# A change to a kernel

A Trainium2 kernel in raw Bass. Each change is traced through the code before it is run; then its result is given, and at the end why.

## The inputs

From the reference program:

~~~python
D_MODEL = 1024
BATCH = 1
SEQ = 1024
DEPTH = 1
DEC_BATCH = 8
DEC_SEQ = 4
PAST_LEN = 1024
PAGE_SIZE = 128
N_HEADS = 8
HEAD_DIM = 64
KV_HEADS = 4
ATT_WIDTH = N_HEADS * HEAD_DIM
IDX_HEADS = 8
IDX_DIM = 64
TOPK_MAX = 256
Q_BLOCK = 128
HG_HEADS = 4
HG_KDIM = 128
HG_VDIM = 128
HG_KWIDTH = HG_HEADS * HG_KDIM
HG_VWIDTH = HG_HEADS * HG_VDIM
HG_CHUNK = 64
D_FF = 2816
ROPE_THETA = 10000.0
NORM_EPS = 1e-6
_SEGMENTS = (ATT_WIDTH, KV_HEADS * HEAD_DIM, KV_HEADS * HEAD_DIM,
             IDX_HEADS * IDX_DIM, IDX_DIM, IDX_HEADS,
             HG_KWIDTH, HG_KWIDTH, HG_VWIDTH, HG_VWIDTH,
             D_MODEL, D_MODEL)
IN_COLS = sum(_SEGMENTS)
kernel_name = 'hybrid_dsa_hgrn2_macaron_step'
F32 = jnp.float32
~~~

The reference program's inputs, by name, type and shape:

~~~text
x_prompt: float32 [1, 1024, 1024]
x_sample: float32 [8, 4, 1024]
cache_k: float32 [1, 80, 128, 4, 64]
cache_v: float32 [1, 80, 128, 4, 64]
cache_idx_k: float32 [1, 80, 128, 64]
state_hgrn: float32 [1, 8, 4, 128, 128]
page_table: int32 [8, 8]
hg_lower_bound: float32 [2, 512]
ffn1_norm: float32 [1, 1024]
ffn1_w_gate: float32 [1, 1024, 2816]
ffn1_w_up: float32 [1, 1024, 2816]
ffn1_w_down: float32 [1, 2816, 1024]
mix_norm: float32 [1, 1024]
w_in: float32 [1, 1024, 5704]
q_norm: float32 [1, 64]
k_norm: float32 [1, 64]
hg_norm: float32 [1, 128]
w_branch_attn: float32 [1, 512, 1024]
w_branch_hgrn: float32 [1, 512, 1024]
w_out: float32 [1, 1024, 1024]
ffn2_norm: float32 [1, 1024]
ffn2_w_gate: float32 [1, 1024, 2816]
ffn2_w_up: float32 [1, 1024, 2816]
ffn2_w_down: float32 [1, 2816, 1024]
~~~

## The kernel

This version passes the check below. Parts that the changes do not touch are left out, as marked.

~~~python
import math
from contextlib import ExitStack
import numpy as np
import concourse.bass as bass
from concourse import mybir
from concourse.bass import DynSlice
F32 = mybir.dt.float32
F32R = mybir.dt.float32r
I32 = mybir.dt.int32
ACT = mybir.ActivationFunctionType
ALU = mybir.AluOpType
AX = mybir.AxisListType
P = 128
D = 1024
KD = D // P
SEQ = 1024
TILES = SEQ // P
TT = TILES + 1
DB, DT = 8, 4
NS = DB * DT
T = SEQ + NS
CH = 352
NCH = T // CH
TP = 1152
CHW = 384
CHUNK = [(0, 384), (384, 384), (768, 288)]
FF = 2816
NFF = FF // P
PAIRS = NFF // 2
EPS = 1e-6
UNIT = 1024
class Scope:
    retired = []
    def __init__(self, nc, tag):
        self.nc, self.tag, self.stack, self.sems, self.cleared = nc, tag, ExitStack(), [], []
        self.blocks = ExitStack()
    def __enter__(self):
        self.stack.__enter__()
        return self
    def __exit__(self, *a):
        self.blocks.close()
        for sem in self.cleared:
            self.nc.release_semaphore(sem)
            Scope.retired.remove(sem)
        Scope.retired.extend(self.sems)
        return self.stack.__exit__(*a)
    def sb(self, name, shape, dt=F32, side=None, align=32):
        return self.stack.enter_context(self.nc.sbuf_tensor(f"{self.tag}_{name}", shape, dt, side=side, align_bytes=align))
    def ps(self, name, shape, dt=F32):
        return self.stack.enter_context(self.nc.psum_tensor(f"{self.tag}_{name}", shape, dt))
    def sem(self, name):
        self.sems.append(self.nc.alloc_semaphore(name=f"{self.tag}_{name}"))
        return self.sems[-1]
    def block(self):
        return self.blocks.enter_context(self.nc.Block())
    def clear_retired(self, pool):
        for sem in Scope.retired:
            pool.sem_clear(sem)
        self.cleared = list(Scope.retired)
# ... lines 60 to 63 left out
def idle_products(nc, out, ident, count):
    for _ in range(count):
        nc.tensor.matmul(out, ident[:, :], ident[:, :], start=True, stop=True)
RAW = 3
# ... lines 68 to 70 left out
class EndRoom:
    def __init__(self, scope):
        self.square_sums = scope.sb("square_sums", [P, T])
        self.root = self.square_sums[:, 0:CHW]
        self.branches = scope.sb("branches", [P, 16 * T], F32R, align=512)
        self.gain = scope.sb("end_gain", [P, KD])
        weights = self.branches[:, 0:12 * UNIT].rearrange("p (a b) -> p a b", b=UNIT)
        self.whi, self.wlo = weights[:, 0:6, :], weights[:, 6:12, :]
        a = self.branches[:, 12 * UNIT:12 * UNIT + 4 * TP].rearrange("p (a b) -> p a b", b=TP)
        self.ahi, self.alo = a[:, 0:2, :], a[:, 2:4, :]
        self.loaded, self.gain_in = scope.sem("end_loaded"), scope.sem("end_gain_in")
        self.w_hi_done, self.w_lo_done = scope.sem("end_hi_done"), scope.sem("end_lo_done")
# ... lines 83 to 95 stand in the diff
            whi = s.sb("whi", [P, 6, UNIT], F32R)
            wlo = s.sb("wlo", [P, 6, UNIT], F32R)
            ahi = s.sb("ahi", [P, 2, TP], F32R)
            alo = s.sb("alo", [P, 2, TP], F32R)
            g = s.sb("gain", [P, KD])
        act_out = s.sb("silu", [P, 2, CHW])
        prod = s.sb("prod", [P, CHW])
        room = s.sb("room", [P, (KD + 1 if given else 12) * CHW])
        small = s.sb("small", [P, 4, TT])
        gu = s.ps("gu", [P, 2, 2, 512])
        dn = s.ps("dn", [P, 4, 512])
        if x_in is not None:
            rows = [room[:, n * D:(n + 1) * D] for n in range(3)]
            gain_rows = room[:, 3 * D:4 * D]
            junk = room[:, 4 * D:4 * D + D // 2].bitcast(mybir.dt.bfloat16)
            sq = room[:, 0:2 * CHW].rearrange("p (a b) -> p a b", a=2)
            full = room[:, 2 * CHW:10 * CHW].rearrange("p (a b) -> p a b", a=KD)
            root = room[:, 11 * CHW:12 * CHW]
        else:
# ... lines 115 to 121 stand in the diff
        logged, rooted, step, scaled = s.sem("logged"), s.sem("rooted"), s.sem("step"), s.sem("scaled")
        h_hi_done, h_lo_done = s.sem("h_hi_done"), s.sem("h_lo_done")
        raw_loaded = [s.sem(f"raw_loaded{n}") for n in range(RAW)]
        if given:
            w_hi_done, w_lo_done = given.w_hi_done, given.w_lo_done
        else:
            w_hi_done, w_lo_done = s.sem("w_hi_done"), s.sem("w_lo_done")
        gu_done, silu_done, prod_done = s.sem("gu_done"), s.sem("silu_done"), s.sem("prod_done")
# ... lines 130 to 149 left out
        def width(n):
            return P if n < TILES else NS
# ... lines 152 to 162 left out
        def _(sp):
            def load(i, u, wait=True):
                if wait:
                    sp.wait_ge(w_lo_done, 6 * i + u - RAW + 1)
                if u < 4:
                    src = gate_or_up(w_gate, w_up, i, u)
                    dst = raw[:, u % RAW, :].rearrange("p (k f) -> p k f", k=KD)
                else:
                    src = wd[DynSlice(2 * i + u - 4, 1)].rearrange("a p n -> (a p) n")
                    dst = raw[:, u % RAW, :]
                sp.dma_start(dst, src).then_inc(raw_loaded[u % RAW], 16)
            if x_in is not None:
                xp = x_in[0][0].rearrange("(n p) d -> n p d", p=P)
                xs = x_in[1].rearrange("b t d -> (b t) d")
                def load_row(n):
                    if n >= 3:
                        sp.wait_ge(y_turned, 2 * n - 4)
                    sp.dma_start(rows[n % 3][0:width(n), :], xp[n] if n < TILES else xs).then_inc(row_loaded[n % 3], 16)
                load_row(0)
                sp.dma_start(ident[:, :], constants).then_inc(ident_in, 16)
# ... lines 183 to 190 left out
                load(0, 3)
                for n in range(5, TT):
                    load_row(n)
                if next_gain is not None:
                    sp.dma_start(g[:, :], next_gain).then_inc(gain_in, 16)
                load(0, 4)
                load(0, 5)
            else:
                for u in range(4, 6):
                    load(0, u)
# ... lines 201 to 206 stand in the diff
                    sp.dma_start(x_out[:, :, cols(c)], xT[:, :, cols(c)]).then_inc(x_stored, 16)
                sp.wait_ge(x_stored, 16 * NCH)
            if y_out is not None:
                yp = y_out[0][0].rearrange("(n p) d -> n p d", p=P)
                ys = y_out[1].rearrange("b t d -> (b t) d")
                for n in range(TT):
                    sp.wait_ge(low_kept, n + 1)
                    sp.wait_ge(high_kept, n + 1)
                    sp.dma_start(yp[n] if n < TILES else ys, rows_out[n % 2][0:width(n), :]).then_inc(row_stored[n % 2], 16)
                for n in range(2):
                    sp.wait_ge(row_stored[n], 16 * ((TT + 1 - n) // 2))
        @block.gpsimd
        def _(pool):
            s.clear_retired(pool)
            def lo(i, u):
                pool.wait_ge(w_hi_done, 6 * i + u + 1)
                nc.gpsimd.tensor_tensor(wlo[:, u, :], raw[:, u % RAW, :], whi[:, u, :], ALU.subtract).then_inc(w_lo_done, 1)
            pool.wait_ge(w_lo_done, 4)
# ... lines 225 to 235 left out
            if next_gain is not None:
                pool.wait_ge(w_lo_done, 6 * PAIRS)
# ... lines 238 to 249 left out
        def _(act):
# ... lines 251 to 262 left out
            def keep_x_low(n):
                act.wait_ge(x_turned, 2 * n + 1)
                nc.scalar.activation(xT[:, 0:HALF, tokens(n)], dn[:, 0, :].rearrange("p (a b) -> p a b", b=P)[:, :, 0:width(n)],
                                     ACT.Copy).then_inc(x_low_kept, 1)
            def keep_y_hi(n):
                for h in range(2):
                    act.wait_ge(y_turned, 2 * n + h + 1)
                    nc.scalar.activation(hhi[:, h * HALF:(h + 1) * HALF, tokens(n)], dn[:, 2 + h, :].rearrange(
                        "p (a b) -> p a b", b=P)[:, :, 0:width(n)], ACT.Copy).then_inc(y_hi_kept, 1)
# ... lines 272 to 288 left out
            def h_hi(e, which=(0, 1)):
# ... lines 290 to 292 left out
                for h in which:
                    act.wait_ge(scaled, 2 * (e - E0) + h + 1)
                    k = slice(h * HALF, (h + 1) * HALF)
                    nc.scalar.activation(hhi[:, k, cols(c)], full[:, k, 0:size(c)], ACT.Copy).then_inc(h_hi_done, 1)
            def hi(i, u):
                if u < 4:
                    if not isinstance(i, int) or i:
                        act.wait_ge(gu_done, QS * i)
                elif not isinstance(i, int) or i:
                    act.wait_ge(down_done, OUTS_PER * i)
                act.wait_ge(raw_loaded[u % RAW], 32 * i + 16 * (u // RAW) + 16 - (16 * (2 if u % RAW == 0 else 1) if given else 0))
                nc.scalar.activation(whi[:, u, :], raw[:, u % RAW, :], ACT.Copy).then_inc(w_hi_done, 1)
# ... lines 305 to 393 left out
        def _(dve):
            steps = [0]
            def done(ins):
                ins.then_inc(step, 1)
                steps[0] += 1
                dve.wait_ge(step, steps[0])
# ... lines 400 to 583 left out
        def _(pe):
# ... lines 585 to 616 left out
            def sums(e):
                w = size(e % NCH)
                if e >= NCH:
# ... lines 620 to 622 left out
                    nc.tensor.matmul(dn[:, 3, 0:w], ones[:, :], total_sq[:, 0:w], start=True, stop=True).then_inc(summed, 1)
# ... lines 624 to 626 left out
            def gate_up(i, q, between=None):
                c, b = q // 2, q % 2
                if c == 0:
                    pe.wait_ge(w_lo_done, 6 * i + 2 * b + 2)
# ... lines 631 to 648 left out
            def down(i, j):
                c, k = j // KD, j % KD
                if j == 0:
                    pe.wait_ge(w_lo_done, 6 * i + 6)
# ... lines 653 to 714 left out
            if y_out is not None:
                n = 0
                for j in range(OUTS_PER):
                    down(LAST, j)
                    c = j // KD
                    if c and j % KD == 1 or j == OUTS_PER - 1:
                        while n < tiles_within(c - 1 if j < OUTS_PER - 1 else c):
                            turn_back(n)
                            n += 1
HD = 64
# ... lines 725 to 739 stand in the diff
    done(nc.vector.tensor_scalar(tmp, tmp, -0.5, 1.5, ALU.mult, ALU.add))
# ... lines 741 to 753 stand in the diff
        inv = s.sb("inv", [P, 4])
        root = s.sb("root", [P, 4])
        tmp = s.sb("tmp", [P, 4])
# ... lines 757 to 763 stand in the diff
        sn = s.sb("sn", [P, TT, HD])
        proj = s.ps("proj", [P, 4, 512])
# ... lines 766 to 772 stand in the diff
        turn_done, kept_done = s.sem("turn_done"), s.sem("kept_done")
        out_stored = [s.sem(f"out_stored{n}") for n in range(4)]
        stage_stored = [s.sem(f"stage_stored{n}") for n in range(2)]
# ... lines 776 to 789 stand in the diff
            return sum(1 for x in range(m) if f(x))
        def stored_before(m, slot):
            return sum(stores(x) for x in range(m) if x % 4 == slot)
        wv = w_in[0].rearrange("(k p) f -> p k f", p=P)
# ... lines 794 to 808 stand in the diff
                sp.dma_start(idx_pages[:, at, :], cache_idx_k[0][DynSlice(page, 1)].rearrange("a s d -> (a s) d")
                             ).then_inc(idx_pages_in, 16)
            for m in range(M):
                c, n = STEPS[m]
                if m == TT:
                    sp.wait_ge(table_in, 16)
                if TT <= m < TT + DB * PAGES // 2:
                    fetch(2 * (m - TT))
# ... lines 817 to 822 stand in the diff
                if stores(m):
                    sp.wait_ge(out_done, m + 1)
                if kind(m) == "k":
                    dst = k_prompt[at] if n < TILES else k_sample
                    sp.dma_start(dst, o).then_inc(out_stored[m % 4], 16)
                elif kind(m) == "v":
                    dst = v_prompt[at] if n < TILES else v_sample
                    sp.dma_start(dst, o).then_inc(out_stored[m % 4], 16)
# ... lines 831 to 860 stand in the diff
                if m < 0 or m >= M or not turns(m):
                    return
                x = count(turns, m)
# ... lines 864 to 886 stand in the diff
                turn(m)
# ... lines 888 to 898 stand in the diff
                c, n = STEPS[m]
                act.wait_ge(turn_done, count(turns, m + 1))
# ... lines 901 to 922 stand in the diff
                    act.wait_ge(inv_done, count(normed, m + 1))
                    nc.scalar.activation(root[:, :], inv[:, :], ACT.Sqrt).then_inc(root_done, 1)
                keep(m - 4)
                if m in SPLIT_AT:
                    hi(SPLIT_AT[m])
            for m in range(M - 4, M):
                keep(m)
        @block.vector
        def _(dve):
            steps = [0]
            def done(ins):
                ins.then_inc(step, 1)
                steps[0] += 1
                dve.wait_ge(step, steps[0])
            def rope(src, n, heads):
                def over(table, a, b):
                    return table[:, n, a:b].unsqueeze(1).broadcast_to([P, heads, b - a])
                h = HD // 2
                a = ra[:, 0:heads * HD].rearrange("p (h d) -> p h d", d=HD)
                b = rb[:, 0:heads * HD].rearrange("p (h d) -> p h d", d=HD)
                done(nc.vector.tensor_tensor(a, src, over(cs, 0, HD), ALU.mult))
# ... lines 944 to 949 stand in the diff
                slot = m % 4
                x = taken[:, slot, :].rearrange("p (h d) -> p h d", d=HD)
                if normed(m):
                    dve.wait_ge(sq_done, count(normed, m + 1))
                    done(nc.vector.tensor_reduce(var[:, :], sq[:, m % 2, :].rearrange("p (h d) -> p h d", d=HD),
                                                 AX.X, ALU.add))
                    done(nc.vector.tensor_scalar(var[:, :], var[:, :], 1.0 / HD, EPS, ALU.mult, ALU.add))
                    nc.vector.reciprocal(inv[:, :], var[:, :]).then_inc(inv_done, 1)
                    dve.wait_ge(root_done, count(normed, m + 1))
                    newton_rsqrt(nc, done, root[:, :], var[:, :], tmp[:, :])
# ... lines 960 to 964 left out
                if m:
                    dve.wait_ge(out_done, m)
                if m >= 4:
                    dve.wait_ge(take_done, m + 1)
                    if turns(m - 4):
                        dve.wait_ge(turn_done, count(turns, m - 3))
                    if stores(m - 4):
                        dve.wait_ge(out_stored[slot], 16 * stored_before(m, slot))
                else:
# ... lines 974 to 986 stand in the diff
                    if kind(m) == "q":
                        o = out[:, slot, :].rearrange("p (r g d) -> p g r d", g=2, d=HD)
                        a = a.rearrange("p (g r) d -> p g r d", g=2)
                        b = b.rearrange("p (g r) d -> p g r d", g=2)
                    else:
                        o = out[:, slot, :].rearrange("p (h d) -> p h d", d=HD)
                    nc.vector.tensor_tensor(o, a, b, ALU.add).then_inc(out_done, 1)
SLABS = TILES - 2 + 1
# ... lines 995 to 998 left out
SW = PAST + DT
PADB = P + DT
# ... lines 1001 to 1008 left out
class FirstWeights:
    def __init__(self, scope):
        self.raw = scope.sb("sel_raw", [P, 2, UNIT], side="right", align=512)
        self.whi = scope.sb("sel_whi", [P, 2, UNIT], F32R, side="right", align=512)
        self.wlo = scope.sb("sel_wlo", [P, 2, UNIT], F32R, side="right", align=512)
        self.loaded = [scope.sem(f"sel_loaded{n}") for n in range(2)]
        self.hi_done, self.lo_done = scope.sem("sel_hi_done"), scope.sem("sel_lo_done")
    def load(self, engine, w_in, col, u):
        engine.dma_start(self.raw[:, u, :].rearrange("p (k f) -> p k f", k=KD),
                         w_in[0].rearrange("(k p) f -> p k f", p=P)[:, :, DynSlice(col, P)]).then_inc(self.loaded[u], 16)
def index_scores(nc, scores, qiT_d, kiT_d, wi_d, pages, pages_in, same_token, new_floor, ident, first, weights):
    with Scope(nc, "idx") as s:
# ... lines 1021 to 1033 left out
        k_raw, wide = relu_room[:, 0:T], relu_room[:, T:T + DB * PADB]
# ... lines 1035 to 1038 left out
        turned = s.ps("turned", [P, 2, 512])
# ... lines 1040 to 1044 left out
        loads = [s.sem("q_new_in"), s.sem("kiT_in"), s.sem("w_in"), s.sem("w_rows_in"), s.sem("sel_in"), s.sem("floor_in")]
        q_new_in, kiT_in, w_in, w_rows_in, sel_in, floor_in = loads
# ... lines 1047 to 1054 left out
        def split_lo(pool, t):
# ... lines 1056 to 1059 left out
            nc.gpsimd.tensor_tensor(q, q_raw[HD:P, :, :], q, ALU.subtract).then_inc(q_lo_done, 1)
            pool.wait_ge(q_lo_done, t - 1)
        @block.sync
        def _(sp):
            sp.dma_start(q_new[:, :, :], qiT_d[:, :, SEQ:T].rearrange("b p t -> p b t")).then_inc(q_new_in, 16)
            sp.dma_start(k_raw, kiT_d[0]).then_inc(kiT_in, 16)
            sp.dma_start(w[:, :, :], wi_d[0:SEQ].rearrange("(n p) h -> p n h", p=P)).then_inc(w_in, 16)
            for h in range(4):
                sp.dma_start(w_rows[NS * h:NS * (h + 1), :], wi_d[SEQ:T, 2 * h:2 * h + 2]).then_inc(w_rows_in, 16)
# ... lines 1069 to 1081 left out
        def _(pool):
            s.clear_retired(pool)
            pool.wait_ge(k_hi_done, 1)
            nc.gpsimd.tensor_tensor(k_lo[:, :], k_raw, k_hi[:, :], ALU.subtract).then_inc(k_lo_done, 1)
            for u in range(2):
                pool.wait_ge(first.hi_done, u + 1)
# ... lines 1088 to 1242 left out
SECTIONS = [("silu", 1608, 2, 0), ("silu", 3144, 2, 4), ("forget", 2120, 2, 8), ("gate", 3656, 8, 16)]
FEATS = 32
def select_keys_and_project(nc, scores, masks, hhi, hlo, w_in, feat_d, table, pages, pages_in, cache_k, first):
    with Scope(nc, "sel") as s:
        raw, whi, wlo = first.raw, first.whi, first.wlo
        stage = s.sb("stage", [P, 2, 2, T])
        over = s.sb("over", [P, SW], mybir.dt.bfloat16)
        equal = s.sb("equal", [P, SW], mybir.dt.bfloat16)
        rank = s.sb("rank", [P, SW])
        count = s.sb("count", [P, SLABS])
# ... lines 1253 to 1258 left out
        proj = s.ps("proj", [P, 2, NCH, 512])
        w_loaded, w_hi_done, w_lo_done = first.loaded, first.hi_done, first.lo_done
        bits_set = s.sem("bits_set")
        proj_done, proj_read, kept_done = s.sem("proj_done"), s.sem("proj_read"), s.sem("kept_done")
        stage_stored = [s.sem(f"stage_stored{n}") for n in range(2)]
        step, passes = s.sem("step"), s.sem("passes")
# ... lines 1265 to 1280 left out
        def _(sp):
            def body(n, i, pair, at_first):
                kind, col, _, at = SECTIONS[n]
# ... lines 1284 to 1321 left out
        def _(act):
            def hi(u, pair):
                act.wait_ge(w_loaded[u], 16 * pair + 16)
                nc.scalar.activation(whi[:, u, :], raw[:, u, :], ACT.Copy).then_inc(w_hi_done, 1)
            def body(n, i, pair, at_first, last=False):
                kind, _, _, at = SECTIONS[n]
# ... lines 1328 to 1352 left out
        def _(dve):
# ... lines 1354 to 1363 left out
            def done(ins, at=None):
                ins.then_inc(step, 1)
                steps[0] += 1
                dve.wait_ge(step, steps[0] if at is None else at)
# ... lines 1368 to 1394 left out
def attention(nc, mixed_d, masks, pages, first_pages_in, table, qT_d, kT_d, v_prompt, v_sample, cache_k, cache_v, causal, own,
# ... lines 1396 to 1399 left out
    with Scope(nc, "att") as s:
# ... lines 1401 to 1412 left out
        wide = s.sb("wide", [P, DB * PADB])
# ... lines 1414 to 1429 left out
        turned = s.ps("turned", [P, 2, 512])
# ... lines 1431 to 1453 left out
        def room(a):
# ... lines 1455 to 1475 left out
        def _(pool):
# ... lines 1477 to 1486 left out
            for G in range(2):
                pool.wait_ge(loaded[f"k{G}"], 32)
                hi, lo = k_hi[:, 2 * G:2 * G + 2, :], k_lo[:, 2 * G:2 * G + 2, :]
# ... lines 1490 to 1740 left out
        def _(dve):
# ... lines 1742 to 1793 left out
            for a in range(len(steps) + 5):
                if a >= 11 and (a - 3) % HEADS == 0:
# ... lines 1796 to 1804 left out
                    for G in range(2):
                        src = out_ps[:, G * half:(G + 1) * half].rearrange("p (g r d) -> p g r d", g=2, r=2)
# ... lines 1807 to 1823 left out
def recurrence(nc, mixed_d, feat_d, hv_d, state_in, state_prompt, state_sample, bound, hg_gain, resets, level_masks,
               ident, ones, xT, x_d, x_in, w_raw, load_first):
    RING = 4
    HALF_AT = (0, 4 * HD)
    with Scope(nc, "hg") as s:
# ... lines 1829 to 1841 left out
        hv = s.sb("hv", [P, TT, P])
# ... lines 1843 to 1866 left out
        turned = s.ps("turned", [P, 512])
# ... lines 1868 to 2194 left out
        def _(dve):
# ... lines 2196 to 2267 left out
            def mask(h, n):
                w = P if n < TILES else NS
                for i, x in halves_of(n):
# ... lines 2271 to 2278 left out
                    to, product = attn[0:w, n % 2 if n < TILES else 2, HALF_AT[x]:], pairs[0:w, i % RING, :]
# ... lines 2280 to 2283 left out
                    else:
                        lo, hi = (products_of(n, x)[y][1] for y in (0, 2))
# ... lines 2286 to 2529 left out
def merge(nc, xT, x_in, mixed_d, feat_d, w_attn, w_hgrn, w_out, raw, w_loaded, ident, ones, end, w_gate, w_up, end_gain):
    RING = 3
    with Scope(nc, "merge") as s:
# ... lines 2533 to 2537 left out
        whi = s.sb("whi", [P, 2, UNIT], F32R)
        wlo = s.sb("wlo", [P, 2, UNIT], F32R)
# ... lines 2540 to 2543 left out
        SQUARES = 2 * RING
# ... lines 2545 to 2549 left out
        ps = s.ps("ps", [P, 2, 2, 512])
# ... lines 2551 to 2554 left out
        w_hi_done, w_lo_done = s.sem("w_hi_done"), s.sem("w_lo_done")
# ... lines 2556 to 2558 left out
        out_done, out_added = s.sem("out_done"), s.sem("out_added")
# ... lines 2560 to 2639 left out
        def _(act):
            def hi(u):
                nc.scalar.activation(whi[:, u, :], raw[:, u, :], ACT.Copy).then_inc(w_hi_done, 1)
            def square(m):
                for c in range(NCH):
# ... lines 2645 to 2648 left out
                    dst = squares[:, n % SQUARES, :] if m else square_sums[:, c * CH:(c + 1) * CH]
# ... lines 2650 to 2690 left out
        def _(dve):
# ... lines 2692 to 2694 left out
            def gate(i, u, c, first):
# ... lines 2696 to 2706 left out
                hi = mhi[:, DynSlice(2 * i + u, 1), c * CH:(c + 1) * CH].rearrange("p a t -> p (a t)")
# ... lines 2708 to 2774 left out
            nc.vector.tensor_scalar(var, ps[:, 0, 0, 0:CHW], 1.0 / D, EPS, ALU.mult, ALU.add).then_inc(var_ready, 1)
# ... lines 2776 to 2787 left out
        def _(pe):
            def body(kind, i, pair, first):
                for u in range(2):
                    pe.wait_ge(w_lo_done, 2 * pair + u + 1)
                    for c in range(NCH):
# ... lines 2793 to 2805 left out
                        else:
# ... lines 2807 to 2814 left out
                            last.then_inc(out_done, 1)
# ... lines 2816 to 2822 left out
            for n in range(6):
# ... lines 2824 to 2828 left out
                pe.wait_ge(w_lo_done, 14 + u + 1)
# ... lines 2830 to 2834 left out
                last.then_inc(out_done, 1)
# ... lines 2836 to 2838 left out
def build(nc, a, o):
    scratch = {name: nc.dram_tensor(f"scratch_{name}", shape, F32).ap()
# ... lines 2841 to 2843 left out
    rows = {n: o[n].rearrange("a b t h d -> (a b t) (h d)") for n in ("k_prompt", "v_prompt", "k_sample", "v_sample")}
    rows |= {n: o[n].rearrange("a b t d -> (a b t) d") for n in ("idx_k_prompt", "idx_k_sample")}
    cache_k, cache_v = (a[n][0].rearrange("n s h d -> n s (h d)") for n in ("cache_k", "cache_v"))
    Scope.retired = []
    with Scope(nc, "core") as s:
        ident = s.sb("ident", [P, P])
        ones = s.sb("ones", [P, P])
        table = s.sb("table", [1, DB * PAGES], I32)
        w_loaded, x_in = [s.sem(f"w_loaded{u}") for u in range(2)], s.sem("x_in")
        values_in = [s.sem(f"values_in{n}") for n in range(SLOTS)]
        idx_pages_in, first_pages_in = s.sem("idx_pages_in"), s.sem("first_pages_in")
# ... lines 2855 to 2865 stand in the diff
                    token_projections(nc, hhi, hlo, a["w_in"], a["q_norm"], a["k_norm"], a["t_cos"], a["t_sin"], ident,
# ... lines 2867 to 2873 stand in the diff
                                 a["t_same_token"], a["t_new_floor"], ident, first, a["w_in"])
                mix = Scope(nc, "mix").__enter__()
                masks = mix.sb("masks", [P, SLABS, SW], mybir.dt.bfloat16)
                pages = mix.sb("pages", [P, SLOTS * PAGES, KV * HD])
                select_keys_and_project(nc, scores, masks, hhi, hlo, a["w_in"], scratch["feat"], table, pages, first_pages_in,
                                        cache_k, first)
        attention(nc, scratch["mixed"], masks, pages, first_pages_in, table, scratch["qT"], scratch["kT"], rows["v_prompt"],
                  rows["v_sample"], cache_k, cache_v, a["t_causal"], a["t_own"], ident, values_in)
        mix.__exit__(None, None, None)
        with Scope(nc, "rear") as rear:
# ... lines 2884 to 2898 left out
            hhi = rear.sb("hhi", [P, KD, TP], F32R, side="right", align=512)
            hlo = rear.sb("hlo", [P, KD, TP], F32R, side="right", align=512)
            feed_forward(nc, "ff2", xT, hhi, hlo, a["ffn2_norm"], a["ffn2_w_gate"], a["ffn2_w_up"], a["ffn2_w_down"], ident,
                         ones, y_out=(o["y_prompt"], o["y_sample"]), given=end)
    with nc.Block() as block:
        @block.gpsimd
        def _(pool):
            for sem in Scope.retired:
# ... lines 2907 to 2955 left out
~~~

## The check

Each version is built for the chip and then run in the instruction-level simulator with its race detector on. The run must end, and the outputs must be finite and agree with the reference within bounds. A version can fail by a data race, a semaphore race, a deadlock, NaN or inf, wrong values, a read of memory that it has not written, or a refusal by the build. The simulator fills memory that was never written with NaN and refuses most reads of bytes that still belong to an earlier tile.

## Change 1, to the kernel above

~~~diff
--- before.py
+++ after.py
@@ -83,13 +83,13 @@
 def gate_or_up(w_gate, w_up, n, u):
     return (w_gate, w_up)[u % 2][0].rearrange("(k p) f -> p k f", p=P)[:, :, DynSlice((2 * n + u // 2) * P, P)]
 def feed_forward(nc, tag, xT, hhi, hlo, gain, w_gate, w_up, w_down, ident, ones, x_in=None, gain_row=None, next_gain=None,
-                 y_out=None, constants=None, x_out=None, given=None):
+                 y_out=None, constants=None, x_out=None, given=None, hand=None):
     HALF = KD // 2
     LAST = PAIRS - 1
     E0 = NCH if x_in is not None else 0
     S0 = NCH if x_in is not None else 1
     with Scope(nc, tag) as s:
-        raw = s.sb("raw", [P, RAW, UNIT])
+        raw = hand.room if hand else s.sb("raw", [P, RAW, UNIT])
         if given:
             whi, wlo, ahi, alo, g = given.whi, given.wlo, given.ahi, given.alo, given.gain
         else:
@@ -115,7 +115,7 @@
             full = room[:, 0:KD * CHW].rearrange("p (a b) -> p a b", a=KD)
             root = room[:, KD * CHW:(KD + 1) * CHW]
         rows_out = [room[:, n * D:(n + 1) * D] for n in range(2)]
-        total_sq = raw[:, 0, 0:CHW]
+        total_sq = raw[:, RAW - 1, 0:CHW]
         sumsq, row_var, row_root, row_tmp = (small[:, n, :] for n in range(4))
         gain_in = given.gain_in if given else s.sem("gain_in")
         squared, summed, var_ready, gathered = s.sem("squared"), s.sem("summed"), s.sem("var_ready"), s.sem("gathered")
@@ -201,6 +201,9 @@
             with sp.Fori(1, PAIRS) as i:
                 for u in range(6):
                     load(i, u)
+            if hand:
+                sp.wait_ge(w_lo_done, 6 * PAIRS - 1)
+                sp.dma_start(hand.first, hand.columns).then_inc(hand.first_in, 16)
             if x_out is not None:
                 for c in range(NCH):
                     sp.wait_ge(down_added, added_through(c))
@@ -725,15 +728,27 @@
 HEADS, KV = 8, 4
 CW = 256
 SROW = P - NS
-CHUNKS = [("ki", 1536, 0), ("q", 0, 0), ("v", 768, 0), ("q", 256, 2), ("hv", 2632, 0), ("k", 512, 0), ("hv", 2888, CW),
-          ("qi", 1024, 0), ("qi", 1280, 2)]
-GROUPS = [(3, 4), (5, 6), (7,), (8,)]
-STEPS = [(0, 0), (0, 1)] + [(c, n + 2 * (c == 0)) for n in range(TT) for c in (1, 2, 0) if n + 2 * (c == 0) < TT]
-STEPS += [(c, n) for group in GROUPS for n in range(TT) for c in group]
-LOAD_AT = {0: 2, 3: 3, 18: 4, 24: 5, 29: 6, 37: 7, 47: 8}
-SPLIT_AT = {0: 2, 13: 3, 23: 4, 31: 5, 36: 6, 49: 7, 54: 8}
+CHUNKS = [("v", 768, 0), ("q", 0, 0), ("hv", 2632, 0), ("q", 256, 2), ("hv", 2888, CW), ("k", 512, 0), ("qi", 1024, 0),
+          ("qk", 1280, 2)]
+LEAD = 3
+PLAIN = [(c, n) for c in (0, 2, 4) for n in range(TT)]
+NORMED = [(c, n) for c in (1, 3, 5) for n in range(TT)]
+STEPS = PLAIN[:LEAD] + [step for j in range(3 * TT - LEAD) for step in (NORMED[j], PLAIN[j + LEAD])]
+STEPS += [step for n in range(LEAD) for step in (NORMED[3 * TT - LEAD + n], (6, n))]
+STEPS += [(6, n) for n in range(LEAD, TT)] + [(7, n) for n in range(TT)]
+LOAD_AT = {1: 2, 5: 3, 12: 4, 16: 5, 25: 6, 40: 7}
+SPLIT_AT = {0: 1, 6: 2, 10: 3, 17: 4, 22: 5, 35: 6, 57: 7}
 WS = 4
 KI_COLS = HD + HEADS
+QK = CW + KI_COLS
+class Hand:
+    def __init__(self, scope, w_in):
+        self.room = scope.sb("hand", [P, RAW, UNIT], side="right")
+        self.first = self.room[:, 0:2, :].rearrange("p a b -> p (a b)").rearrange("p (k c) -> p k c", c=CW)
+        self.out = self.room[:, 2, :].rearrange("p (a b) -> p a b", b=CW)
+        at = CHUNKS[0][1]
+        self.columns = w_in[0].rearrange("(k p) f -> p k f", p=P)[:, :, at:at + CW]
+        self.first_in = scope.sem("first_in")
 def newton_rsqrt(nc, done, root, var, tmp):
     done(nc.vector.tensor_tensor(tmp, root, root, ALU.mult))
     done(nc.vector.tensor_tensor(tmp, tmp, var, ALU.mult))
@@ -741,13 +756,16 @@
     done(nc.vector.tensor_tensor(root, root, tmp, ALU.mult))
 def token_projections(nc, hhi, hlo, w_in, q_gain, k_gain, cos, sin, ident, qT_d, kT_d, qiT_d, kiT_d, wi_d, hv_d,
                       k_prompt, k_sample, v_prompt, v_sample, ki_prompt, ki_sample, table, page_table, idx_pages, idx_pages_in,
-                      cache_idx_k):
+                      cache_idx_k, hand):
     NC = len(CHUNKS)
     M = NC * TT
+    KEEP_LATER = 4
     with Scope(nc, "tok") as s:
-        raw = s.sb("raw", [P, 2, KD, CW])
+        raw = [hand.first, s.sb("raw", [P, KD, CW])[:, :, :]]
         whi = s.sb("whi", [P, WS, KD, CW], F32R)
         wlo = s.sb("wlo", [P, WS, KD, CW], F32R)
+        ki_in = s.sb("ki_in", [P, 4, KI_COLS])
+        ki_out = s.sb("ki_out", [P, 2, 2 * HD + HEADS])
         taken = s.sb("taken", [P, 4, CW])
         sq = s.sb("sq", [P, 2, CW])
         var = s.sb("var", [P, 4])
@@ -757,7 +775,7 @@
         xn = s.sb("xn", [P, CW])
         ra = s.sb("ra", [P, CW])
         rb = s.sb("rb", [P, CW])
-        out = s.sb("out", [P, 4, CW])
+        out = hand.out
         stage = s.sb("stage", [P, 2, 2, T])
         gains = s.sb("gains", [P, 2, HD])
         cs = s.sb("cs", [P, TT, HD])
@@ -766,7 +784,9 @@
         turned = s.ps("turned", [P, 2, 4, P])
         w_loaded = [s.sem(f"w_loaded{n}") for n in range(2)]
         tables_in, table_in = s.sem("tables_in"), s.sem("table_in")
+        first_hi, first_lo = s.sem("first_hi"), s.sem("first_lo")
         w_hi_done, w_lo_done = s.sem("w_hi_done"), s.sem("w_lo_done")
+        ki_stored = [s.sem(f"ki_stored{n}") for n in range(2)]
         proj_done, take_done, sq_done = s.sem("proj_done"), s.sem("take_done"), s.sem("sq_done")
         inv_done, root_done = s.sem("inv_done"), s.sem("root_done")
         step, out_done = s.sem("step"), s.sem("out_done")
@@ -776,14 +796,19 @@
         block = s.block()
         def kind(m):
             return CHUNKS[STEPS[m][0]][0]
-        def width(c):
-            return KI_COLS if CHUNKS[c][0] == "ki" else CW
         def normed(m):
-            return kind(m) in "qk"
+            return kind(m) in ("q", "k")
         def turns(m):
             return kind(m) not in ("v", "hv")
         def stores(m):
-            return {"k": 1, "v": 1, "hv": 1, "ki": 2}.get(kind(m), 0)
+            return int(kind(m) in ("k", "v", "hv"))
+        def weights(w, c):
+            if kind_of(c) == "qk":
+                wide = w[:, 0:2, :, :].rearrange("p s k c -> p (s k c)")[:, 0:KD * QK]
+                return wide.rearrange("p (k c) -> p k c", c=QK)
+            return w[:, c % WS, :, :]
+        def kind_of(c):
+            return CHUNKS[c][0]
         def stage_of(c):
             return sum(1 for x in CHUNKS[:c] if x[0] not in ("v", "hv"))
         def count(f, m):
@@ -794,15 +819,28 @@
         @block.sync
         def _(sp):
             def load(c):
-                if c >= 2:
+                if c == 2:
+                    sp.wait_ge(first_lo, 2)
+                elif c > 2:
+                    sp.wait_ge(w_lo_done, c - 2)
+                at = CHUNKS[c][1]
+                sp.dma_start(raw[c % 2], wv[:, :, at:at + CW]).then_inc(w_loaded[c % 2], 16)
+                if kind_of(c) == "qk":
                     sp.wait_ge(w_lo_done, c - 1)
-                w, at = width(c), CHUNKS[c][1]
-                sp.dma_start(raw[:, c % 2, :, 0:w], wv[:, :, at:at + w]).then_inc(w_loaded[c % 2], 16)
-            load(0)
+                    sp.dma_start(raw[(c + 1) % 2][:, :, 0:KI_COLS], wv[:, :, at + CW:at + QK]).then_inc(w_loaded[(c + 1) % 2], 16)
+            def store_stage(m):
+                c = STEPS[m][0]
+                sp.wait_ge(kept_done, count(turns, m + 1))
+                dst = {"q": qT_d, "k": kT_d, "qi": qiT_d, "qk": qiT_d}[kind(m)]
+                b, at = CHUNKS[c][2], stage_of(c) % 2
+                sp.dma_start(dst[b:b + 2].rearrange("b p t -> p b t"), stage[:, at, :, :]).then_inc(stage_stored[at], 16)
+                if kind(m) == "qk":
+                    sp.dma_start(kiT_d[0:1].rearrange("b p t -> p b t"), stage[:, 1 - at, 0:1, :]
+                                 ).then_inc(stage_stored[1 - at], 16)
+            load(1)
             for dst, src in ((gains[:, 0, :], q_gain.partition_broadcast(P)), (gains[:, 1, :], k_gain.partition_broadcast(P)),
                              (cs[:, :, :], cos), (sn[:, :, :], sin)):
                 sp.dma_start(dst, src).then_inc(tables_in, 16)
-            load(1)
             sp.dma_start(table[:, :], page_table.rearrange("(a b) n -> a (b n)", a=1)).then_inc(table_in, 16)
             def fetch(at):
                 page = sp.value_load(table[0:1, at:at + 1], min_val=0, max_val=N_POOL - 1)
@@ -817,6 +855,8 @@
                     fetch(2 * (m - TT) + 1)
                 if m in LOAD_AT:
                     load(LOAD_AT[m])
+                if m >= KEEP_LATER and STEPS[m - KEEP_LATER][1] == TT - 1 and turns(m - KEEP_LATER):
+                    store_stage(m - KEEP_LATER)
                 rows = slice(0, P) if n < TILES else slice(SROW, P)
                 at = slice(n * P, (n + 1) * P)
                 o = out[rows, m % 4, :]
@@ -831,30 +871,29 @@
                 elif kind(m) == "hv":
                     dst = hv_d[n * P:n * P + (P if n < TILES else NS), CHUNKS[c][2]:CHUNKS[c][2] + CW]
                     sp.dma_start(dst, o).then_inc(out_stored[m % 4], 16)
-                elif kind(m) == "ki":
+                elif kind(m) == "qk":
+                    sp.wait_ge(out_done, m + 1)
                     dst = ki_prompt[at] if n < TILES else ki_sample
-                    sp.dma_start(dst, o[:, 0:HD]).then_inc(out_stored[m % 4], 16)
+                    sp.dma_start(dst, ki_out[rows, n % 2, 0:HD]).then_inc(ki_stored[n % 2], 16)
                     dst = wi_d[n * P:n * P + (P if n < TILES else NS)]
-                    sp.dma_start(dst, o[:, 2 * HD:2 * HD + HEADS]).then_inc(out_stored[m % 4], 16)
-                if n == TT - 1 and turns(m):
-                    sp.wait_ge(kept_done, count(turns, m + 1))
-                    dst = {"q": qT_d, "k": kT_d, "qi": qiT_d, "ki": kiT_d}[kind(m)]
-                    b = CHUNKS[c][2]
-                    nb = 1 if kind(m) == "ki" else 2
-                    sp.dma_start(dst[b:b + nb].rearrange("b p t -> p b t"), stage[:, stage_of(c) % 2, 0:nb, :]
-                                 ).then_inc(stage_stored[stage_of(c) % 2], 16)
+                    sp.dma_start(dst, ki_out[rows, n % 2, 2 * HD:2 * HD + HEADS]).then_inc(ki_stored[n % 2], 16)
+            store_stage(M - 1)
             for slot in range(4):
                 sp.wait_ge(out_stored[slot], 16 * stored_before(M, slot))
             for slot in range(2):
-                sp.wait_ge(stage_stored[slot], 16 * ((stage_of(NC) + 1 - slot) // 2))
+                sp.wait_ge(ki_stored[slot], 32 * ((TT + 1 - slot) // 2))
+            for slot in range(2):
+                sp.wait_ge(stage_stored[slot], 16 * 3)
         @block.gpsimd
         def _(pool):
             s.clear_retired(pool)
-            for c in range(NC):
-                w = width(c)
-                pool.wait_ge(w_hi_done, c + 1)
-                nc.gpsimd.tensor_tensor(wlo[:, c % WS, :, 0:w], raw[:, c % 2, :, 0:w], whi[:, c % WS, :, 0:w],
-                                        ALU.subtract).then_inc(w_lo_done, 1)
+            for c in range(1, NC):
+                hi, lo = weights(whi, c), weights(wlo, c)
+                pool.wait_ge(w_hi_done, c)
+                last = nc.gpsimd.tensor_tensor(lo[:, :, 0:CW], raw[c % 2], hi[:, :, 0:CW], ALU.subtract)
+                if kind_of(c) == "qk":
+                    last = nc.gpsimd.tensor_tensor(lo[:, :, CW:QK], raw[(c + 1) % 2][:, :, 0:KI_COLS], hi[:, :, CW:QK], ALU.subtract)
+                last.then_inc(w_lo_done, 1)
         @block.tensor
         def _(pe):
             def turn(m):
@@ -864,23 +903,28 @@
                 if x >= 2:
                     pe.wait_ge(kept_done, x - 1)
                 pe.wait_ge(out_done, m + 1)
-                for b in range(1 if kind(m) == "ki" else 2):
+                for b in range(2):
                     last = nc.tensor.transpose(turned[:, x % 2, b, :], out[:, m % 4, b * P:(b + 1) * P], ident[:, :])
+                if kind(m) == "qk":
+                    last = nc.tensor.transpose(turned[:, x % 2, 2, :], ki_out[:, STEPS[m][1] % 2, 0:2 * HD], ident[:, :])
                 last.then_inc(turn_done, 1)
-            idle_products(nc, proj[:, 3, 0:P], ident, 12)
+            idle_products(nc, proj[:, 3, 0:P], ident, 6)
             for m in range(M):
                 c, n = STEPS[m]
-                w = width(c)
-                if n == 0:
-                    pe.wait_ge(w_lo_done, c + 1)
+                w = QK if kind(m) == "qk" else CW
+                hi, lo = weights(whi, c), weights(wlo, c)
+                if n == 0 and c:
+                    pe.wait_ge(w_lo_done, c)
                 if m >= 4:
                     pe.wait_ge(take_done, m - 3)
                 tok = slice(n * P, (n + 1) * P) if n < TILES else slice(T - P, T)
                 for k in range(KD):
                     ps = proj[:, m % 4, 0:w]
-                    nc.tensor.matmul(ps, hhi[:, k, tok], whi[:, c % WS, k, 0:w], start=(k == 0), stop=False)
-                    nc.tensor.matmul(ps, hhi[:, k, tok], wlo[:, c % WS, k, 0:w], start=False, stop=False)
-                    last = nc.tensor.matmul(ps, hlo[:, k, tok], whi[:, c % WS, k, 0:w], start=False, stop=(k == KD - 1))
+                    if m == 0 and k % (KD // 2) == 0:
+                        pe.wait_ge(first_lo, 1 + k // (KD // 2))
+                    nc.tensor.matmul(ps, hhi[:, k, tok], hi[:, k, :], start=(k == 0), stop=False)
+                    nc.tensor.matmul(ps, hhi[:, k, tok], lo[:, k, :], start=False, stop=False)
+                    last = nc.tensor.matmul(ps, hlo[:, k, tok], hi[:, k, :], start=False, stop=(k == KD - 1))
                 last.then_inc(proj_done, 1)
                 turn(m - 3)
             for m in range(M - 3, M):
@@ -888,11 +932,15 @@
         @block.scalar
         def _(act):
             def hi(c):
-                w = width(c)
-                act.wait_ge(w_loaded[c % 2], 16 * (c // 2) + 16)
-                if c >= WS:
+                to = weights(whi, c)
+                act.wait_ge(w_loaded[c % 2], 16 * ((c + 1) // 2))
+                if kind_of(c) == "qk":
+                    act.wait_ge(w_loaded[(c + 1) % 2], 16 * (c // 2 + 1))
+                    act.wait_ge(proj_done, max(STEPS.index((x, TT - 1)) for x in (c - 2, c - 3)) + 1)
+                    nc.scalar.activation(to[:, :, CW:QK], raw[(c + 1) % 2][:, :, 0:KI_COLS], ACT.Copy)
+                elif c >= WS:
                     act.wait_ge(proj_done, STEPS.index((c - WS, TT - 1)) + 1)
-                nc.scalar.activation(whi[:, c % WS, :, 0:w], raw[:, c % 2, :, 0:w], ACT.Copy).then_inc(w_hi_done, 1)
+                nc.scalar.activation(to[:, :, 0:CW], raw[c % 2], ACT.Copy).then_inc(w_hi_done, 1)
             def keep(m):
                 if m < 0 or m >= M or not turns(m):
                     return
@@ -901,22 +949,26 @@
                 at = stage_of(c)
                 if n == 0 and at >= 2:
                     act.wait_ge(stage_stored[at % 2], 16 * (at // 2))
-                nb = 1 if kind(m) == "ki" else 2
+                if n == 0 and kind(m) == "qk":
+                    act.wait_ge(stage_stored[1 - at % 2], 16 * 2)
                 x = count(turns, m) % 2
-                if n < TILES:
-                    dst, src = stage[:, at % 2, 0:nb, n * P:(n + 1) * P], turned[:, x, 0:nb, :]
-                else:
-                    dst, src = stage[:, at % 2, 0:nb, SEQ:T], turned[:, x, 0:nb, SROW:P]
-                nc.scalar.activation(dst, src, ACT.Copy).then_inc(kept_done, 1)
-            hi(0)
-            hi(1)
+                to, cols = (slice(n * P, (n + 1) * P), slice(0, P)) if n < TILES else (slice(SEQ, T), slice(SROW, P))
+                last = nc.scalar.activation(stage[:, at % 2, :, to], turned[:, x, 0:2, cols], ACT.Copy)
+                if kind(m) == "qk":
+                    last = nc.scalar.activation(stage[:, 1 - at % 2, 0, to], turned[:, x, 2, cols], ACT.Copy)
+                last.then_inc(kept_done, 1)
+            act.wait_ge(hand.first_in, 16)
+            for x in range(2):
+                k = slice(x * KD // 2, (x + 1) * KD // 2)
+                nc.scalar.activation(whi[:, 0, k, :], hand.first[:, k, :], ACT.Copy).then_inc(first_hi, 1)
             for m in range(M):
                 c, n = STEPS[m]
-                w = width(c)
                 act.wait_ge(proj_done, m + 1)
                 if m >= 4:
                     act.wait_ge(out_done, m - 3)
-                nc.scalar.activation(taken[:, m % 4, 0:w], proj[:, m % 4, 0:w], ACT.Copy).then_inc(take_done, 1)
+                if kind(m) == "qk":
+                    nc.scalar.activation(ki_in[:, m % 4, :], proj[:, m % 4, CW:QK], ACT.Copy)
+                nc.scalar.activation(taken[:, m % 4, :], proj[:, m % 4, 0:CW], ACT.Copy).then_inc(take_done, 1)
                 if normed(m):
                     act.wait_ge(take_done, m + 1)
                     nc.scalar.activation(sq[:, m % 2, :], taken[:, m % 4, :], ACT.Square).then_inc(sq_done, 1)
@@ -944,6 +996,10 @@
                 done(nc.vector.tensor_tensor(b[:, :, 0:h], src[:, :, h:HD], over(sn, 0, h), ALU.mult))
                 done(nc.vector.tensor_tensor(b[:, :, h:HD], src[:, :, 0:h], over(sn, h, HD), ALU.mult))
                 return a, b
+            for x in range(2):
+                k = slice(x * KD // 2, (x + 1) * KD // 2)
+                dve.wait_ge(first_hi, x + 1)
+                nc.vector.tensor_tensor(wlo[:, 0, k, :], hand.first[:, k, :], whi[:, 0, k, :], ALU.subtract).then_inc(first_lo, 1)
             dve.wait_ge(tables_in, 64)
             for m in range(M):
                 c, n = STEPS[m]
@@ -974,13 +1030,17 @@
                     dve.wait_ge(take_done, m + 1)
                 if not turns(m):
                     nc.vector.tensor_copy(out[:, slot, :], taken[:, slot, :]).then_inc(out_done, 1)
-                elif kind(m) == "ki":
-                    x = x[:, 0:1, :]
-                    a, b = rope(x, n, 1)
-                    o = out[:, slot, :].rearrange("p (h d) -> p h d", d=HD)
+                elif kind(m) == "qk":
+                    a, b = rope(x, n, 4)
+                    done(nc.vector.tensor_tensor(out[:, slot, :].rearrange("p (h d) -> p h d", d=HD), a, b, ALU.add))
+                    if n >= 2:
+                        dve.wait_ge(turn_done, count(turns, m - 1))
+                        dve.wait_ge(ki_stored[n % 2], 32 * (n // 2))
+                    a, b = rope(ki_in[:, slot, 0:HD].rearrange("p (h d) -> p h d", d=HD), n, 1)
+                    o = ki_out[:, n % 2, 0:2 * HD].rearrange("p (h d) -> p h d", d=HD)
                     done(nc.vector.tensor_tensor(o[:, 0:1, :], a, b, ALU.add))
                     done(nc.vector.tensor_copy(o[:, 1:2, :], o[:, 0:1, :]))
-                    nc.vector.tensor_scalar(out[:, slot, 2 * HD:2 * HD + HEADS], taken[:, slot, HD:HD + HEADS],
+                    nc.vector.tensor_scalar(ki_out[:, n % 2, 2 * HD:2 * HD + HEADS], ki_in[:, slot, HD:KI_COLS],
                                             float(HEADS) ** -0.5, None, ALU.mult).then_inc(out_done, 1)
                 else:
                     a, b = rope(x, n, 4)
@@ -2855,11 +2915,13 @@
         with Scope(nc, "front") as front:
             hhi = front.sb("hhi", [P, KD, TP], F32R, side="right", align=512)
             hlo = front.sb("hlo", [P, KD, TP], F32R, side="right", align=512)
+            hand_over = Scope(nc, "over").__enter__()
+            hand = Hand(hand_over, a["w_in"])
             with Scope(nc, "x1") as x1:
                 xT = x1.sb("xT", [P, KD, T], align=512)
                 feed_forward(nc, "ff1", xT, hhi, hlo, None, a["ffn1_w_gate"], a["ffn1_w_up"], a["ffn1_w_down"], ident, ones,
                              x_in=(a["x_prompt"], a["x_sample"]), gain_row=a["ffn1_norm"][0], next_gain=a["mix_norm"],
-                             constants=a["t_ident"], x_out=scratch["x"])
+                             constants=a["t_ident"], x_out=scratch["x"], hand=hand)
             with Scope(nc, "proj") as proj:
                 with Scope(nc, "fetch") as fetch:
                     idx_pages = fetch.sb("idx_pages", [P, DB * PAGES, HD])
@@ -2867,7 +2929,8 @@
                                       scratch["qT"], scratch["kT"], scratch["qiT"], scratch["kiT"], scratch["wi"],
                                       scratch["hv"], rows["k_prompt"], rows["k_sample"], rows["v_prompt"], rows["v_sample"],
                                       rows["idx_k_prompt"], rows["idx_k_sample"], table, a["page_table"], idx_pages,
-                                      idx_pages_in, a["cache_idx_k"])
+                                      idx_pages_in, a["cache_idx_k"], hand)
+                    hand_over.__exit__(None, None, None)
                     scores = proj.sb("scores", [P, SLABS, SW], side="right")
                     first = FirstWeights(proj)
                     index_scores(nc, scores, scratch["qiT"], scratch["kiT"], scratch["wi"], idx_pages, idx_pages_in,
~~~

### Trace

1. Diff walk.
- `feed_forward`: `raw = hand.room if hand`; `total_sq` moves from raw slot 0 to slot 2; SP adds a wait on `w_lo_done` and a DMA into `hand.first` on `first_in`.
- `CHUNKS` goes from 9 to 8, with "ki" folded into "qk". `STEPS`, `LOAD_AT` and `SPLIT_AT` are new, and class `Hand` is added.
- `token_projections`: `raw` becomes a list; `ki_in`, `ki_out`, `first_hi`, `first_lo` and `ki_stored` are new; `out` is `hand.out`.
- Helpers `normed`, `stores`, `weights` and `kind_of` change. SP gets a new `load` and `store_stage`, Pool a new loop, PE a third transpose, ACT a new `hi` and `keep`, DVE a first split and a qk branch.
- `build`: scope `over` is opened before x1 and closed after the token projections.

2. Does the early DMA hit live raw data in ff1? PAIRS is 11, so 66 low splits exist. Slots go by `u % RAW`: in the last trip u=3 is in slot 0, u=4 in slot 1, u=5 in slot 2. `sp.wait_ge(w_lo_done, 6 * PAIRS - 1)` waits for 65, which is u=4's subtract, itself behind that slot's `w_hi_done`. Slots 0 and 1 are then read out, and `hand.first` covers exactly `room[:, 0:2, :]`, 2048 floats = 8 x 256. The slots are free.

3. `total_sq` is now in slot 2, which u=5 may still be using. The printed Pool line `pool.wait_ge(w_lo_done, 6 * PAIRS)` stands under `next_gain`; the lines writing `total_sq` are left out. In ff2, `load(0, 5)` fills slot 2 at the start, so would a use of `total_sq` there clash? The printed matmul on it sits under `if e >= NCH`, while ff2 starts at E0 = 0 and has no `next_gain`. Nothing printed shows a clash.

4. Lifetime of `first_in` and the room. `first_in` belongs to scope `over`, so the `clear_retired` at the token phase does not clear it. ACT waits `hand.first_in` 16 before reading. `over` closes after the token scope has closed its block, and only then is `scores` allocated on the right. Nothing reads the room afterwards.

5. Space in the token phase, bytes per partition: hhi and hlo 73728, hand 12288, raw 8192, whi and wlo 65536, ki_in 1152, ki_out 1088, taken 4096, sq 2048, xn/ra/rb 3072, stage 16896, gains 512, cs and sn 4608, ident and ones 1024, table 256, idx_pages 16384, four small tiles padded to 128. The sum is 211008. The Trainium skill's SBUF page gives about 208 KiB, 212992, usable. The printed ff1 tiles alone sum to about 212160 with xT's alignment, unchanged since raw only changes sides. It fits. PSUM: proj has four banks with QK = 328 floats inside 512, and `turned` index 2 stays in its bank of 4 x 128 floats.

6. The step table. Chunk 0 sits at m = 0,1,2,4,...,14; chunk 2 at 16..32 even; chunk 4 at 34..50 even; chunks 1, 3, 5 at odd 3..19, 21..37, 39..55. Chunk 6 is at 52, 54, 56, 57..62 and chunk 7 at 63..71. That is 3 + 48 + 6 + 6 + 9 = 72 = M.

7. Raw slots and counts. `load(2)` waits `first_lo` 2, so DVE has finished with `hand.first`, and ACT before it through `first_hi`. `load(c)` waits c-2, the former user of the slot; Pool counts one per c from 1. `w_loaded[1]` is 16, 32, 48, 64 for c = 1, 3, 5, 7, matching `16 * ((c + 1) // 2)`. `w_loaded[0]` is 16, 32, 48 for 2, 4, 6, then 64 for the ki columns, matching `16 * (c // 2 + 1)`. The ki DMA waits `w_lo_done` 6, so chunk 6 has left raw[0].

8. Weight slots. hi(4) waits proj_done 15, hi(5) 20, hi(6) 33. hi(7) covers `w[:, 0:2]`, 8 x 328 = 2624 of 4096 floats, over chunks 4 and 5. It waits max(50, 55) + 1 = 56. The matching wlo writes are behind `w_hi_done`. The first of its two ACT copies carries no increment; the second does. The Trainium skill calls ScalarE's queue strict FIFO, and the outputs are disjoint, so the later increment serves both. On Pool each core takes its share of both subtracts in turn, and the second completes only when all cores signal. PE waits c at the first step of c, and for m=0 waits `first_lo` 1 at k=0 and 2 at k=4, the halves just written.

9. Can SP and ACT block each other through loads? load(2) at SP m=1 needs only the first split; hi(2) is at ACT m=6. load(4) at m=12 needs hi(2); load(5) at 16 needs hi(3) at ACT 10; load(6) at 25 needs hi(4) at ACT 17; load(7) at 40 needs hi(6) at ACT 35, itself fed by load(6). Each need lies earlier than the position asking, so no cycle arises.

10. `sq[:, m % 2, :]` now always falls in slot 1, because every normed m is odd. Could Square at m=5 overwrite what DVE reads for m=3? Ring waits do not cover it, but ACT in step 3 waits `inv_done`, count(normed, 4), and the reciprocal follows the reduce held by `done`. The overwrite is therefore ordered.

11. Stage slots. `stage_of` gives c1:0, c3:1, c5:2, c6:3, c7:4. Slot 0 serves c1, c5, c7; slot 1 serves c3, c6 and the ki part. Stores are issued at SP m = 23, 41, 59, 66 and after the loop. keep waits 16 for c5, 16 for c6, and 32 on both slots for c7. Final waits are 48 each, matching three stores. The interleaved c5 and c6 use different slots, and `kept_done` counts turning steps in m order.

12. The tightest circle is keep(63) at ACT m=67, needing c6's store. SP issues that at m=66, after passing out_done 66 at m=65. DVE m=65 (n=2) needs turn 63, from PE m=66, which needs take_done 63 and the kept of 61 at ACT 65. It also needs `ki_stored[0]` 32 from SP m=63. Only earlier work is needed, so the store gets out and ACT 67 proceeds.

13. ki buffers. `ki_in` slot m%4 is rewritten after out_done m-3. DVE rewrites `ki_out` slot n%2 at n >= 2 only after `turn_done` through m-2 and `32 * (n // 2)`, both DMAs of n-2 at full count. End waits are 160 and 128, for five and four trips. Columns 0:128 are written by the add and the copy before the transpose; 128:136 by the scalar op carrying out_done. The ra and rb reuse is separated by `done` on the preceding add.

14. The `out` ring: DVE waits the turn of m-4 or the store of m-4 before reusing slot m%4; for the first four steps the room's last use was in ff1, before its block ended. Values: columns 1280 + 256 = 1536 and width 72 reproduce the old ki segment; the head order of qi is unchanged, and only "q" permutes. `normed` uses a tuple, so "qk" is not normed.

15. Weighing: no fault is met. The riskiest new access is the cross-phase DMA into `hand.first`, closed by `w_lo_done` 65 on one side and `act.wait_ge(hand.first_in, 16)` on the other. What remains is the left-out writer of `total_sq`. The forecast is that the version passes.

Verdict before the run: it passes the check (chance of passing: 84 in 100).

### Result

The version passed the check. It also gave the right result on a Trainium2 chip.

## Why change 1 passed

A near version deadlocked:

~~~text
DeadlockException: Deadlock detected!
simulate(): machine quiescent with 7 timeline(s) still parked — deadlock:
  Core 0: DVE waits for PE, PE waits for ACT, ACT waits for SP, SP waits for DVE.
  The program has branches, so an instruction said to be still to come may never run.
  Core 0: DVE is stuck at I-7542 (EventSemaphore, just before kernel.py:995): tok_turn_done (Sem167) is 38 and must be >= 39. PE I-5883 (Matmult, kernel.py:909) would add 1, but comes 3 instructions after I-5880, where PE is stuck; 6 more instructions would add to it.
[cut]
~~~

From that version to this one:

~~~diff
--- before.py
+++ after.py
@@ -760,5 +760,5 @@
     NC = len(CHUNKS)
     M = NC * TT
-    KEEP_LATER = 5
+    KEEP_LATER = 4
     with Scope(nc, "tok") as s:
         raw = [hand.first, s.sb("raw", [P, KD, CW])[:, :, :]]
@@ -856,4 +856,6 @@
                 if m in LOAD_AT:
                     load(LOAD_AT[m])
+                if m >= KEEP_LATER and STEPS[m - KEEP_LATER][1] == TT - 1 and turns(m - KEEP_LATER):
+                    store_stage(m - KEEP_LATER)
                 rows = slice(0, P) if n < TILES else slice(SROW, P)
                 at = slice(n * P, (n + 1) * P)
@@ -876,6 +878,4 @@
                     dst = wi_d[n * P:n * P + (P if n < TILES else NS)]
                     sp.dma_start(dst, ki_out[rows, n % 2, 2 * HD:2 * HD + HEADS]).then_inc(ki_stored[n % 2], 16)
-                if m >= KEEP_LATER and STEPS[m - KEEP_LATER][1] == TT - 1 and turns(m - KEEP_LATER):
-                    store_stage(m - KEEP_LATER)
             store_stage(M - 1)
             for slot in range(4):
~~~

The easiest place to break is the handover of `stage` slot 1 from chunk 6 to the ki part of "qk". `keep(63)`, at ACT trip 67, waits `stage_stored[1 - at % 2]` at 32, and the second 16 comes from `store_stage(62)`. That call now stands ahead of the `out_done` wait, with `KEEP_LATER = 4`. SP therefore reaches it at trip 66 after waiting for no more than `out_done` 66, from trip 65. It then waits `kept_done` 36, which `keep(62)` gives at ACT trip 66.

The near version called it at the end of trip 67, behind `sp.wait_ge(out_done, m + 1)`, that is 68. DVE in trip 67 (n = 4) waits `count(turns, m - 1)`, 39, as the message shows. The 39th turn is step 65, issued by PE at trip 68. It needs `kept_done` 37, which is `keep(63)`, and that waits for the store SP has not reached. This is the message's DVE, PE, ACT, SP circle. Its "6 more instructions" fit the turns of steps 66 to 71. That PE and ACT wait on exactly these two semaphores is likely; the printed part of the message does not name theirs.

The rule comes from the code: the store must be issued before SP waits on work that needs it. By the counts, either the 4 or the move alone would open this circle; neither was run alone.

The trace in hindsight. The forecast was right. Step 12 decided it: it takes `keep(63)` at ACT 67, the store at SP 66 and `out_done` 66, and finds only earlier work needed. The near version's circle runs through the same semaphores, two DVE trips later. Recounted: the 72 steps of step 6, the 211008 bytes of step 5, the stores at 23, 41, 59 and 66, and the final waits of 48, 160 and 128 all agree with the code. Step 3 rested on left-out lines for the writer of `total_sq`; the passing run settles that doubt for the checker, and the chip gave the right result in its run. Step 15 called the DMA into `hand.first` the riskiest access; the near version shows that the store's place was the narrow one.

To carry over. When a store is postponed in an in-order issue loop, list the waits standing before it in its new trip. Then follow each through the other engines' lags to see whether any needs the buffer that the store frees.
